# A change to a kernel

A Trainium2 kernel in Tile for eight cores. Each change is traced through the code before it is run; then its result is given, and at the end why.

## The inputs

From the reference program:

~~~python
D_MODEL = 1024
BATCH = 1
SEQ = 512
DEPTH = 1
GRID_W = 64
EPS = 1e-6
NEG_INF = -1e30
NA_HEADS = 8
NA_HEAD_DIM = 64
NA_WIN_H = 8
NA_WIN_W = 16
NA_QBLOCK_W = 16
NA_BAND_W = NA_QBLOCK_W + NA_WIN_W
NA_WIDTH = NA_HEADS * NA_HEAD_DIM
MLA_HEADS = 8
MLA_QK_NOPE = 64
MLA_QK_ROPE = 32
MLA_V_DIM = 64
MLA_Q_LORA = 256
MLA_KV_LORA = 128
MLA_QBLOCK = 128
MLA_WIDTH = MLA_HEADS * MLA_V_DIM
ROPE_THETA = 10000.0
MIX_WIDTH = NA_WIDTH + MLA_WIDTH
D_IN = 3 * NA_WIDTH + MLA_Q_LORA + MLA_KV_LORA + MLA_QK_ROPE
D_FF = 2816
kernel_name = "hybrid_na_mla_macaron_block"
_drawn_inputs = setup_float32
def setup_float32(seed: int = 0) -> dict:
    key = jax.random.key(0)
    ks = iter(jax.random.split(key, 32))
    def w(shape, fan_in):
        return jax.random.normal(next(ks), shape, jnp.float32) * (fan_in ** -0.5)
    def gain(n):
        return 1.0 + 0.05 * jax.random.normal(next(ks), (DEPTH, n), jnp.float32)
    L = DEPTH
    return {
        "x": jax.random.normal(next(ks), (BATCH, SEQ, D_MODEL), jnp.float32),
        "ffn1_pre_g": gain(D_MODEL),
        "ffn1_w_gu": w((L, D_MODEL, 2 * D_FF), D_MODEL),
        "ffn1_w_down": w((L, D_FF, D_MODEL), D_FF),
        "ffn1_post_g": gain(D_MODEL),
        "mix_pre_g": gain(D_MODEL),
        "w_in": w((L, D_MODEL, D_IN), D_MODEL),
        "na_rpb": 0.1 * jax.random.normal(next(ks), (L, NA_HEADS, 2 * NA_WIN_H - 1, 2 * NA_WIN_W - 1), jnp.float32),
        "mla_q_norm_g": gain(MLA_Q_LORA),
        "mla_w_uq": w((L, MLA_Q_LORA, MLA_HEADS * (MLA_QK_NOPE + MLA_QK_ROPE)), MLA_Q_LORA),
        "mla_kv_norm_g": gain(MLA_KV_LORA),
        "mla_w_ukv": w((L, MLA_KV_LORA, MLA_HEADS * (MLA_QK_NOPE + MLA_V_DIM)), MLA_KV_LORA),
        "na_out_norm_g": gain(NA_WIDTH),
        "mla_out_norm_g": gain(MLA_WIDTH),
        "w_out": w((L, MIX_WIDTH, D_MODEL), MIX_WIDTH),
        "mix_post_g": gain(D_MODEL),
        "ffn2_pre_g": gain(D_MODEL),
        "ffn2_w_gu": w((L, D_MODEL, 2 * D_FF), D_MODEL),
        "ffn2_w_down": w((L, D_FF, D_MODEL), D_FF),
        "ffn2_post_g": gain(D_MODEL),
    }
def setup_float32(seed=0):
    import zlib
    import numpy as np
    out = dict(_drawn_inputs(seed))
    spreads = {}
    factors = {'ffn2_post_g': 3.595}
    for name, (base, spread) in spreads.items():
        noise = np.random.default_rng([zlib.crc32(name.encode()), seed]).standard_normal(out[name].shape)
        drawn = base * np.exp(spread * noise) if base else spread * noise
        out[name] = __import__('jax').numpy.asarray(drawn.astype(out[name].dtype))
    for name, factor in factors.items():
        out[name] = (out[name] * factor).astype(out[name].dtype)
    return out
def setup_inputs():
    return {k: jnp.asarray(v).astype(jnp.bfloat16) for k, v in setup_float32(0).items()}
~~~

## The kernel

This version passes the check below. Lines that stand in the diff are not repeated here, as marked.

~~~python
import ml_dtypes
import numpy as np
import concourse.bass as bass
from concourse import mybir
S8 = ("core_a", "core_b", "hbm")
GR = [list(range(8))]
BF = mybir.dt.bfloat16
F32 = mybir.dt.float32
AF = mybir.ActivationFunctionType
OP = mybir.AluOpType
EPS = 1e-6
D, S, FF = 1024, 512, 2816
FC = FF // 8
MT = [(0, 128), (128, 128), (256, 96)]
def input_shard_spec():
    return {
        "ffn1_w_down": (None, S8, None),
        "ffn2_w_down": (None, S8, None),
        "mla_w_uq": (None, None, S8),
        "mla_w_ukv": (None, None, S8),
        "na_rpb": (None, S8, None, None),
    }
def _rope_tables():
    t = np.arange(S)
    row, col = (t % 8).astype(np.float32), (t // 8).astype(np.float32)
    inv = 1.0 / (10000.0 ** (np.arange(8, dtype=np.float32) / 8))
    ang = np.concatenate([row[:, None] * inv, col[:, None] * inv], axis=-1)
    c, s = np.cos(ang).T, np.sin(ang).T
    c2, s2 = np.concatenate([c, c]), np.concatenate([s, s])
    tk = np.concatenate([np.zeros((64, S)), c2, s2]).astype(np.float32)
    sc = 96.0 ** -0.5
    tq = np.concatenate([np.full((64, S), sc), c2 * sc, s2 * sc]).astype(np.float32)
    return tq, tk
def _consts():
    ident = np.eye(128, dtype=np.float32)
    o1024 = np.full((128, 128), 1.0 / 1024, np.float32)
    blk = np.zeros((128, 128), np.float32)
    blk[:64, :64] = 1.0 / 512
    blk[64:, 64:] = 1.0 / 512
    o256 = np.full((128, 128), 1.0 / 256, np.float32)
    o128 = np.full((128, 128), 1.0 / 128, np.float32)
    dup = np.zeros((128, 128), np.float32)
# ... lines 43 to 49 stand in the diff
        for p in range(128):
            m[b - p % 8 + 7, b, p] = 1
    return m.astype(ml_dtypes.bfloat16)
BS = [0, 8, 24, 32]
def _na_mask():
    m = np.zeros((128, 4, 32), np.float32)
    for n in range(4):
        for p in range(128):
            qc = 16 * n + p // 8
            ws = min(max(qc - 8, 0), 48)
            for i in range(32):
                kc = BS[n] + i
                if not (ws <= kc < ws + 16):
                    m[p, n, i] = -1e30
    return m
def kernel(tc, ins, outs):
# ... lines 66 to 90 stand in the diff
        G.dma_start(out=g_sb[48:56, 0:64], in_=ins["na_out_norm_g"][0].rearrange("(a b) -> a b", b=64))
        G.dma_start(out=g_sb[48:56, 64:128], in_=ins["mla_out_norm_g"][0].rearrange("(a b) -> a b", b=64))
        G.dma_start(out=g_sb[56:58, :], in_=ins["mla_q_norm_g"][0].rearrange("(a b) -> a b", b=128))
# ... lines 94 to 118 stand in the diff
        SY.dma_start(out=wuq0[:], in_=ins["mla_w_uq"][0].rearrange("(a p) c -> p a c", p=128))
        wkv0 = sb([128, 128], name="wkv0")
        SY.dma_start(out=wkv0[:], in_=ins["mla_w_ukv"][0])
        tq = sb([128, 512], F32, name="tq")
        SY.dma_start(out=tq[:], in_=tq_d[:])
        tk = sb([128, 64], F32, name="tk")
        SY.dma_start(out=tk[:], in_=tk_d[:, bass.ds(pid * 64, 64)])
        msk = sb([128, 4, 32], F32, name="msk")
        SY.dma_start(out=msk[:], in_=msk_d[:])
        rp = sb([15, 64], name="rp")
        G.memset(rp[:], 0.0)
# ... lines 130 to 296 stand in the diff
                for kt in range(8):
                    w = wkr[:, kt, :] if ci == 3 else wsh[:, kt, ci * 128 : ci * 128 + 128]
# ... lines 299 to 357 stand in the diff
            Q = sb([128, 512], name="Q")
            V.tensor_tensor(out=Q[:], in0=pq[:], in1=tq[:], op=OP.mult)
            pk = ps()
            T.matmul(pk[:], lhsT=wk[:], rhs=ckv[:], start=True, stop=False)
            T.matmul(pk[:], lhsT=ident, rhs=ag2[:, :, 3, :], start=False, stop=True)
            K = sb([128, 512], name="K")
            A.copy(out=K[:], in_=pk[:])
            pvm = ps((128, 4, 64))
            for i in range(4):
# ... lines 367 to 419 stand in the diff
~~~

## The check

Each version is built for the chip and then run in the instruction-level simulator with its race detector on. The run must end, and the outputs must be finite and agree with the reference within bounds. A version can fail by a data race, a semaphore race, a deadlock, NaN or inf, wrong values, a read of memory that it has not written, or a refusal by the build. The simulator fills memory that was never written with NaN and refuses most reads of bytes that still belong to an earlier tile. Tile gives a tile its slot at its first write; tiles of one tag take their slots in the order in which the code first writes them, while other ready work may be reordered; a deadlock over slots is found when the kernel is built. The race detector takes semaphore waits and drains, with what follows from them, as order. Queue order serves between TensorE's matmuls and transposes, except in the row-tile case below; on another engine it does not order a compute instruction's write after an earlier compute instruction's read, whatever the distance. It also counts as data races, when nothing orders them, two engines on one PSUM bank and 32-partition quadrant, reads included; two matmuls from different row tiles of one tiling mode into one bank and quadrant; and two Pool instructions in which different Q7 cores both read or both write the same 16 partitions, the cores being counted from each operand's start partition. A wait on an engine's compute instruction covers its earlier compute instructions. Most reads of SBUF or PSUM bytes last written under another tensor's name are refused, padding included.

## Change 1, to the kernel above

~~~diff
--- before.py
+++ after.py
@@ -43,7 +43,7 @@
     for m in range(64, 96):
         dup[m, m] = dup[m + 32, m] = 1
         dup[m, m + 32] = dup[m + 32, m + 32] = 1
-    return np.stack([ident, o1024, blk, o256, o128, dup], axis=1).astype(ml_dtypes.bfloat16)
+    return np.stack([o1024, blk, o256, o128, dup], axis=1).astype(ml_dtypes.bfloat16)
 def _sel():
     m = np.zeros((15, 8, 128), np.float32)
     for b in range(8):
@@ -66,25 +66,33 @@
     nc = tc.nc
     pid = nc.partition_id()
     V, A, G, T, SY = nc.vector, nc.scalar, nc.gpsimd, nc.tensor, nc.sync
+    X = mybir.AxisListType.X
     tq_np, tk_np = _rope_tables()
     tq_d = nc.inline_tensor(tq_np, name="tq_tab")
     tk_d = nc.inline_tensor(tk_np, name="tk_tab")
+    id_d = nc.inline_tensor(np.eye(128, dtype=np.float32).astype(ml_dtypes.bfloat16), name="id_tab")
     cst_d = nc.inline_tensor(_consts(), name="cst_tab")
     msk_d = nc.inline_tensor(_na_mask(), name="msk_tab")
+    sel_d = nc.inline_tensor(_sel(), name="sel_tab")
     scr = nc.dram_tensor("rpb_scr", [128, 512], BF)
-    sel_d = nc.inline_tensor(_sel(), name="sel_tab")
     with tc.tile_pool(name="sb", bufs=1) as P, tc.tile_pool(name="wk", bufs=2) as W, tc.psum_pool(name="ps", bufs=8) as PS:
         def ps(shape=(128, 512), dt=F32):
             return PS.tile(list(shape), dt, tag="ps", name="ps")
         def sb(shape, dt=BF, name=None, tag=None):
             return P.tile(list(shape), dt, name=name, tag=tag or name)
+        eps_t = sb([128, 1], F32, name="eps_t")
+        V.memset(eps_t[:], EPS)
+        zt = sb([128, 512], name="zt")
+        V.memset(zt[:], 0.0)
+        A.preload_act_table_set("natural_log_exp_and_others")
         xt = sb([128, 4, 1024], name="xt")
-        xv = ins["x"][0].rearrange("(a c) d -> c a d", a=8)
+        xv = ins["x"][0].rearrange("(a r h j) d -> h r j a d", a=8, r=8, h=2)
         for i in range(4):
-            (SY if i % 2 == 0 else A).dma_start(out=xt[:, i, :], in_=xv[16 * i : 16 * i + 16])
-        cst = sb([128, 6, 128], name="cst")
-        G.dma_start(out=cst[:], in_=cst_d[:])
-        ident, o1024, blk, o256, o128, dup = (cst[:, i, :] for i in range(6))
+            for q in range(4):
+                (SY if q % 2 == 0 else A).dma_start(out=xt[32 * q : 32 * q + 32, i, :], in_=xv[i // 2, 4 * (i % 2) + q])
+        ident_t = sb([128, 128], name="ident")
+        G.dma_start(out=ident_t[:], in_=id_d[:])
+        ident = ident_t[:]
         g_sb = sb([59, 128], name="g_sb")
         for j, nm in enumerate(["ffn1_pre_g", "ffn1_post_g", "mix_pre_g", "mix_post_g", "ffn2_pre_g", "ffn2_post_g"]):
             G.dma_start(out=g_sb[8 * j : 8 * j + 8, :], in_=ins[nm][0].rearrange("(a b) -> a b", b=128))
@@ -94,25 +102,30 @@
         G.dma_start(out=g_sb[58:59, :], in_=ins["mla_kv_norm_g"][0].rearrange("(a b) -> a b", b=128))
         wgu, wdn = {}, {}
         def load_gu(l, eng):
-            wgu[l] = sb([128, 8, 2, FC], name=f"wgu{l}")
-            src = ins[f"ffn{l}_w_gu"][0].rearrange("(kt p) (g c) -> p kt g c", p=128, g=2)
-            for kt in range(8):
-                eng.dma_start(out=wgu[l][:, kt], in_=src[:, kt, :, bass.ds(pid * FC, FC)])
+            wgu[l] = []
+            src = ins[f"ffn{l}_w_gu"][0].rearrange("(kt p) (g c) -> g p kt c", p=128, g=2)
+            for m, (o, w) in enumerate(MT):
+                t = sb([128, 2, 8, w], name=f"wgu{l}_{m}")
+                wgu[l].append(t)
+                for gi in range(2):
+                    eng.dma_start(out=t[:, gi], in_=src[gi, :, :, bass.ds(pid * FC + o, w)])
         def load_dn(l, eng):
             wdn[l] = sb([128, 3, 1024], name=f"wdn{l}")
             src = ins[f"ffn{l}_w_down"][0]
             eng.dma_start(out=wdn[l][:, 0:2, :], in_=src[0:256, :].rearrange("(a p) d -> p a d", p=128))
             eng.dma_start(out=wdn[l][0:96, 2, :], in_=src[256:352, :])
         load_gu(1, SY)
+        load_dn(1, SY)
+        cst = sb([128, 5, 128], name="cst")
+        SY.dma_start(out=cst[:], in_=cst_d[:])
+        o1024, blk, o256, o128, dup = (cst[:, i, :] for i in range(5))
         xo = sb([64, 1024], name="xo")
-        SY.dma_start(out=xo[:], in_=xv[bass.ds(pid * 8, 8)])
-        load_dn(1, SY)
+        SY.dma_start(out=xo[:], in_=ins["x"][0].rearrange("(a c) d -> c a d", a=8)[bass.ds(pid * 8, 8)])
         winv = ins["w_in"][0].rearrange("(kt p) c -> p kt c", p=128)
-        wqk = sb([128, 8, 128], name="wqk")
-        SY.dma_start(out=wqk[:, :, 0:64], in_=winv[:, :, bass.ds(pid * 64, 64)])
-        SY.dma_start(out=wqk[:, :, 64:128], in_=winv[:, :, bass.ds(pid * 64 + 512, 64)])
-        wv = sb([128, 8, 64], name="wv")
-        SY.dma_start(out=wv[:], in_=winv[:, :, bass.ds(pid * 64 + 1024, 64)])
+        wqkv = sb([128, 8, 256], name="wqkv")
+        G.memset(wqkv[:, :, 192:256], 0.0)
+        for k in range(3):
+            SY.dma_start(out=wqkv[:, :, 64 * k : 64 * k + 64], in_=winv[:, :, bass.ds(pid * 64 + 512 * k, 64)])
         wsh = sb([128, 8, 416], name="wsh")
         SY.dma_start(out=wsh[:], in_=winv[:, :, 1536:1952])
         wuq0 = sb([128, 2, 96], name="wuq0")
@@ -130,167 +143,192 @@
         G.dma_start(out=rp[:, 16:47], in_=ins["na_rpb"][0][0])
         sel = sb([15, 8, 128], name="sel")
         G.dma_start(out=sel[:], in_=sel_d[:])
-        rps = PS.tile([128, 8, 64], F32, tag="ps", name="ps")
-        for b in range(8):
-            T.matmul(rps[:, b, :], lhsT=sel[:, b, :], rhs=rp[:], start=True, stop=True)
-        rpx = sb([128, 8, 64], name="rpx")
-        A.copy(out=rpx[:], in_=rps[:])
-        G.dma_start(out=scr[:], in_=rpx[:].rearrange("p b w -> p (b w)"))
-        bias0 = sb([128, 3, 8, 32], name="bias0")
-        for di, delta in enumerate((0, 8, 16)):
-            src = bass.AP(tensor=scr, offset=31 - delta, ap=[[4095, 16], [512, 8], [64, 8], [1, 32]])
-            G.dma_start(out=bias0[:, di], in_=src)
         wo = sb([128, 8, 1024], name="wo")
         wov = ins["w_out"][0].rearrange("(h r p) d -> h p r d", h=2, p=64)
         SY.dma_start(out=wo[0:64], in_=wov[0])
         SY.dma_start(out=wo[64:128], in_=wov[1])
         load_gu(2, SY)
         load_dn(2, SY)
-        gps = ps((128, 64), BF)
-        T.transpose(gps[:, 0:59], g_sb[:], ident[0:59, 0:59])
-        gT = sb([128, 59], F32, name="gT")
-        V.tensor_copy(out=gT[:], in_=gps[:, 0:59])
-        gx = {}
-        def gexp(nm, c0, mul):
-            gx[nm] = sb([128, 8, 64], name="gx_" + nm)
-            G.tensor_scalar(out=gx[nm][:], in0=gT[:, c0 : c0 + 8].unsqueeze(2).to_broadcast([128, 8, 64]), scalar1=mul, scalar2=None, op0=OP.mult)
-        gexp("post1", 8, 0.5)
-        gexp("mixpre", 16, 1.0)
-        gexp("mixpost", 24, 1.0)
-        gexp("pre2", 32, 1.0)
-        gexp("post2", 40, 0.5)
-        gexp("out", 48, 1.0)
-        wuq = sb([128, 2, 128], name="wuq")
-        for a in range(2):
-            gs = gT[:, 56 + a : 57 + a]
-            G.tensor_scalar(out=wuq[:, a, 0:96], in0=wuq0[:, a, :], scalar1=gs, scalar2=None, op0=OP.mult)
-            G.tensor_scalar(out=wuq[:, a, 96:112], in0=wuq0[:, a, 80:96], scalar1=gs, scalar2=-1.0, op0=OP.mult, op1=OP.mult)
-            G.tensor_scalar(out=wuq[:, a, 112:128], in0=wuq0[:, a, 64:80], scalar1=gs, scalar2=None, op0=OP.mult)
-        wk = sb([128, 128], name="wkx")
-        G.memset(wk[:, 64:128], 0.0)
-        G.tensor_scalar(out=wk[:, 0:64], in0=wkv0[:, 0:64], scalar1=gT[:, 58:59], scalar2=None, op0=OP.mult)
-        wvm = sb([128, 64], name="wvm")
-        G.tensor_scalar(out=wvm[:], in0=wkv0[:, 64:128], scalar1=gT[:, 58:59], scalar2=None, op0=OP.mult)
-        wkr = sb([128, 8, 128], name="wkr")
-        G.memset(wkr[:, :, 0:64], 0.0)
-        G.tensor_copy(out=wkr[:, :, 64:96], in_=wsh[:, :, 384:416])
-        G.tensor_scalar(out=wkr[:, :, 96:112], in0=wsh[:, :, 400:416], scalar1=-1.0, scalar2=None, op0=OP.mult)
-        G.tensor_copy(out=wkr[:, :, 112:128], in_=wsh[:, :, 384:400])
-        bias = sb([128, 4, 32, 8], name="bias")
-        for n, di in enumerate((0, 1, 1, 2)):
-            G.tensor_tensor(out=bias[:, n].rearrange("p i b -> p b i"), in0=bias0[:, di], in1=msk[:, n, :].unsqueeze(1).to_broadcast([128, 8, 32]), op=OP.add)
         vn = sb([128, 7, 128], name="vn")
-        G.memset(vn[:, :, 64:128], 1.0)
+        G.memset(vn[:, :, 64:128], 0.0)
         vm = sb([128, 4, 128], name="vm")
-        G.memset(vm[:, :, 0:64], 1.0)
-        eps_t = sb([128, 1], F32, name="eps_t")
-        G.memset(eps_t[:], EPS)
-        rs1 = sb([128, 8, 512], name="rs1")
-        ag1 = sb([128, 8, 8, 64], name="ag1")
+        G.memset(vm[:, :, 0:64], 0.0)
+        rs1 = [[sb([128, 8, 128], name=f"rs1_{h}{j}") for j in range(2)] for h in range(2)]
+        rs2 = [[sb([128, 8, 128], name=f"rs2_{h}{j}") for j in range(2)] for h in range(2)]
+        ag1 = [sb([128, 8, 8, 32], name=f"ag1_{h}") for h in range(2)]
+        ag3 = [sb([128, 8, 8, 32], name=f"ag3_{h}") for h in range(2)]
         ag2 = sb([128, 8, 4, 64], name="ag2")
         a2a = sb([128, 8, 64], name="a2a")
-        ag3 = sb([128, 8, 8, 64], name="ag3")
-        rs2 = sb([128, 8, 512], name="rs2")
-        fin = sb([64, 8, 1024], name="fin")
-        def rstd_of(ms, width, name, eng_out=F32):
+        fin = [sb([32, 8, 1024], name=f"fin_{h}") for h in range(2)]
+        recvs = [t for g in (*rs1, *rs2, ag1, ag3, fin) for t in g] + [ag2, a2a]
+        def rstd_of(ms, width, scale=1.0, tag="rst"):
             l = W.tile([128, width], F32, tag="lnt", name="lnt")
-            A.activation(l[:], ms, AF.Ln, bias=eps_t[:], scale=1.0)
-            r = sb([128, width], F32, name=name)
+            A.activation(l[:], ms, AF.Ln, bias=eps_t[:], scale=scale)
+            r = W.tile([128, width], F32, tag=tag, name=tag)
             A.activation(r[:], l[:], AF.Exp, scale=-0.5)
             return r
-        with tc.collective(replica_groups=GR, sems=7, shared_outs=[t[:] for t in (rs1, ag1, ag2, a2a, ag3, rs2, fin)]) as cc:
-            def allgather(k, dst, src):
-                inc = cc.remote_dma_broadcast_einops(dst, src, remote_sem=cc.sems[k], repeat="R p f -> S p R f")
-                cc.wait_inc(cc.sems[k], inc, acquire=[dst])
-            def alltoall(k, dst, src):
-                inc = cc.remote_dma_broadcast_einops(dst, src, remote_sem=cc.sems[k], rearrange="R p S f -> S p R f")
-                cc.wait_inc(cc.sems[k], inc, acquire=[dst])
-            def ffn(l, rhs_of, part):
-                pg = [ps() for _ in MT]
-                pu = [ps() for _ in MT]
-                for kt in range(8):
-                    r = rhs_of(kt)
-                    for gi, pp in ((0, pg), (1, pu)):
-                        for m, (o, w) in enumerate(MT):
-                            T.matmul(pp[m][0:w, :], lhsT=wgu[l][:, kt, gi, o : o + w], rhs=r, start=kt == 0, stop=kt == 7)
-                act = sb([128, 3, 512], name=f"act{l}", tag="act")
+        wps = ps()
+        for _ in range(11):
+            T.matmul(wps[:], lhsT=zt[:, 0:128], rhs=zt[:], start=True, stop=True)
+        with tc.collective(replica_groups=GR, sems=16, shared_outs=[t[:] for t in recvs]) as cc:
+            slots = iter(cc.sems)
+            def allgather(dst, src):
+                sem = next(slots)
+                inc = cc.remote_dma_broadcast_einops(dst, src, remote_sem=sem, repeat="R p f -> S p R f")
+                cc.wait_inc(sem, inc, acquire=[dst])
+            def alltoall(dst, src):
+                sem = next(slots)
+                inc = cc.remote_dma_broadcast_einops(dst, src, remote_sem=sem, rearrange="R p S f -> S p R f")
+                cc.wait_inc(sem, inc, acquire=[dst])
+            def ffn_gu(l, h, rhs_of):
+                act = sb([128, 3, 256], name=f"act{l}_{h}", tag=f"act_{h}")
                 for m, (o, w) in enumerate(MT):
-                    sg = W.tile([128, 512], BF, tag="sg", name="sg")
-                    A.activation(sg[0:w, :], pg[m][0:w, :], AF.Silu)
-                    V.tensor_tensor(out=act[0:w, m, :], in0=pu[m][0:w, :], in1=sg[0:w, :], op=OP.mult)
-                for dt in range(8):
-                    po = ps()
-                    for m, (o, w) in enumerate(MT):
-                        T.matmul(po[:], lhsT=wdn[l][0:w, m, dt * 128 : dt * 128 + 128], rhs=act[0:w, m, :], start=m == 0, stop=m == 2)
-                    dst = part[:, :, dt, :]
-                    srcv = po[:].rearrange("p (s t) -> p s t", t=64)
-                    if dt % 2 == 0:
-                        A.copy(out=dst, in_=srcv)
+                    p_ = ps((128, 2, 256))
+                    for gi in range(2):
+                        for kt in range(8):
+                            T.matmul(p_[0:w, gi, :], lhsT=wgu[l][m][:, gi, kt, :], rhs=rhs_of(kt), start=kt == 0, stop=kt == 7)
+                    sg = W.tile([128, 256], BF, tag="sg", name="sg")
+                    last = A.activation(sg[0:w, :], p_[0:w, 0, :], AF.Silu)
+                    V.tensor_tensor(out=act[0:w, m, :], in0=p_[0:w, 1, :], in1=sg[0:w, :], op=OP.mult)
+                return act, last
+            def ffn_down(l, h, act, recv):
+                for j in range(2):
+                    part = sb([128, 8, 4, 32], name=f"part{l}_{h}{j}", tag=f"part_{h}{j}")
+                    for d2 in range(2):
+                        po = ps((128, 2, 256))
+                        for e in range(2):
+                            dt = 4 * j + 2 * d2 + e
+                            for m, (o, w) in enumerate(MT):
+                                T.matmul(po[:, e, :], lhsT=wdn[l][0:w, m, dt * 128 : dt * 128 + 128], rhs=act[0:w, m, :], start=m == 0, stop=m == 2)
+                        dst = part[:, :, 2 * d2 : 2 * d2 + 2, :].rearrange("p s e t -> p e s t")
+                        srcv = po[:].rearrange("p e (s t) -> p e s t", t=32)
+                        if d2 == 0:
+                            A.copy(out=dst, in_=srcv)
+                        else:
+                            V.tensor_copy(out=dst, in_=srcv)
+                    alltoall(recv[j][:], part[:].rearrange("p s a t -> p s (a t)"))
+            def gb(c0, n, w):
+                return gT[:, c0 : c0 + n].unsqueeze(2).to_broadcast([128, n, w])
+            def bc(r, n, w):
+                return r.unsqueeze(1).to_broadcast([128, n, w])
+            def stats(parts, w):
+                ms = ps((128, w))
+                k = 0
+                for src, n in parts:
+                    sq = W.tile([128, n, w], BF, tag="sq", name="sq")
+                    A.activation(sq[:], src, AF.Square)
+                    for e in range(n):
+                        T.matmul(ms[:], lhsT=o1024, rhs=sq[:, e, :], start=k == 0, stop=k == 7)
+                        k += 1
+                return rstd_of(ms[:], w)
+            def post_add(parts, w, gcol, hprev, name):
+                fg = W.tile([128, 8, w], F32, tag="fg", name="fg")
+                k = 0
+                for src, n in parts:
+                    V.tensor_tensor(out=fg[:, k : k + n, :], in0=src, in1=gb(gcol + k, n, w), op=OP.mult)
+                    k += n
+                rs = stats(parts, w)
+                V.tensor_tensor(out=fg[:], in0=fg[:], in1=bc(rs[:], 8, w), op=OP.mult)
+                hh = sb([128, 8, w], F32, name=name)
+                V.tensor_tensor(out=hh[:], in0=fg[:], in1=hprev, op=OP.add)
+                return hh
+            def reduce_own(recv):
+                out = []
+                for j in range(2):
+                    f = ps((128, 4, 32))
+                    for r in range(8):
+                        T.matmul(f[:].rearrange("p a t -> p (a t)"), lhsT=ident, rhs=recv[j][:, r, :], start=r == 0, stop=r == 7)
+                    out.append((f[:], 4))
+                return out
+            gT = sb([128, 59], F32, name="gT")
+            gps = ps((128, 64), BF)
+            T.transpose(gps[:, 0:59], g_sb[:], ident[0:59, 0:59])
+            V.tensor_copy(out=gT[:], in_=gps[:, 0:59])
+            V.tensor_scalar(out=gT[:, 8:16], in0=gT[:, 8:16], scalar1=0.5, scalar2=None, op0=OP.mult)
+            V.tensor_scalar(out=gT[:, 40:48], in0=gT[:, 40:48], scalar1=0.5, scalar2=None, op0=OP.mult)
+            ss = sb([128, 4], F32, name="ss")
+            dg = sb([128, 4, 128], name="dg")
+            xn = sb([128, 8, 512], name="xn")
+            rstds = []
+            for h in range(2):
+                for u in range(2):
+                    i = 2 * h + u
+                    junk = W.tile([128, 1024], BF, tag="junk", name="junk")
+                    if u == 0:
+                        A.activation(junk[:], xt[:, i, :], AF.Square, accum_out=ss[:, i : i + 1])
                     else:
-                        V.tensor_copy(out=dst, in_=srcv)
-            def stats8(src, name):
-                sq = W.tile([128, 8, 64], BF, tag="sq", name="sq")
-                A.activation(sq[:], src, AF.Square)
-                ms = ps((128, 64))
-                for dt in range(8):
-                    T.matmul(ms[:], lhsT=o1024, rhs=sq[:, dt, :], start=dt == 0, stop=dt == 7)
-                return rstd_of(ms[:], 64, name)
-            def bc(r):
-                return r[:].unsqueeze(1).to_broadcast([128, 8, 64])
-            def reduce_own(recv):
-                f = ps()
-                for r in range(8):
-                    T.matmul(f[:], lhsT=ident, rhs=recv[:, r, :], start=r == 0, stop=r == 7)
-                return f[:].rearrange("p (a t) -> p a t", t=64)
-            def post_add(f, gname, hprev, name):
-                rs = stats8(f, "rs_" + name)
-                fg = W.tile([128, 8, 64], F32, tag="fg", name="fg")
-                V.tensor_tensor(out=fg[:], in0=f, in1=gx[gname][:], op=OP.mult)
-                V.tensor_tensor(out=fg[:], in0=fg[:], in1=bc(rs), op=OP.mult)
-                h = sb([128, 8, 64], F32, name=name)
-                V.tensor_tensor(out=h[:], in0=fg[:], in1=hprev[:], op=OP.add)
-                return h
-            def pre_norm(h, gname, name):
-                rs = stats8(h[:], "rs_" + name)
-                hg = W.tile([128, 8, 64], F32, tag="fg", name="hg")
-                V.tensor_tensor(out=hg[:], in0=h[:], in1=gx[gname][:], op=OP.mult)
-                hn = sb([128, 8, 64], name=name)
-                V.tensor_tensor(out=hn[:], in0=hg[:], in1=bc(rs), op=OP.mult)
-                return hn
-            ss = sb([128, 4], F32, name="ss")
-            for i in range(4):
-                junk = W.tile([128, 1024], BF, tag="junk", name="junk")
-                if i % 2 == 0:
-                    A.activation(junk[:], xt[:, i, :], AF.Square, accum_out=ss[:, i : i + 1])
-                else:
-                    V.scalar_tensor_tensor(out=junk[:], in0=xt[:, i, :], scalar=1.0, in1=xt[:, i, :], op0=OP.mult, op1=OP.mult, accum_out=ss[:, i : i + 1])
-            lx = sb([128, 4], F32, name="lx")
-            A.activation(lx[:], ss[:], AF.Ln, bias=eps_t[:], scale=1.0 / 1024)
-            rx = sb([128, 4], F32, name="rx")
-            A.activation(rx[:], lx[:], AF.Exp, scale=-0.5)
-            dg = sb([128, 4, 128], name="dg")
-            for i in range(4):
-                V.tensor_scalar(out=dg[:, i, :], in0=ident, scalar1=rx[:, i : i + 1], scalar2=None, op0=OP.mult)
-            xn = sb([128, 8, 512], name="xn")
-            for dt in range(8):
-                p_ = ps()
-                for i in range(4):
-                    T.matmul(p_[:, i * 128 : i * 128 + 128], lhsT=xt[:, i, dt * 128 : dt * 128 + 128], rhs=dg[:, i, :], start=True, stop=True)
-                if dt % 2 == 0:
-                    A.activation(xn[:, dt, :], p_[:], AF.Copy, scale=gT[:, dt : dt + 1])
-                else:
-                    V.tensor_scalar(out=xn[:, dt, :], in0=p_[:], scalar1=gT[:, dt : dt + 1], scalar2=None, op0=OP.mult)
-            part1 = sb([128, 8, 8, 64], name="part1", tag="part")
-            ffn(1, lambda kt: xn[:, kt, :], part1)
-            alltoall(0, rs1[:], part1[:].rearrange("p s a t -> p s (a t)"))
+                        V.scalar_tensor_tensor(out=junk[:], in0=xt[:, i, :], scalar=1.0, in1=xt[:, i, :], op0=OP.mult, op1=OP.mult, accum_out=ss[:, i : i + 1])
+                rx = rstd_of(ss[:, 2 * h : 2 * h + 2], 2, 1.0 / 1024, "rx")
+                for u in range(2):
+                    V.tensor_scalar(out=dg[:, 2 * h + u, :], in0=ident, scalar1=rx[:, u : u + 1], scalar2=None, op0=OP.mult)
+                for d2 in range(4):
+                    p_ = ps((128, 2, 256))
+                    for e in range(2):
+                        for u in range(2):
+                            T.matmul(p_[:, e, u * 128 : u * 128 + 128], lhsT=xt[:, 2 * h + u, (2 * d2 + e) * 128 : (2 * d2 + e) * 128 + 128], rhs=dg[:, 2 * h + u, :], start=True, stop=True)
+                    for e in range(2):
+                        dt = 2 * d2 + e
+                        if e == 0:
+                            lastx = A.activation(xn[:, dt, 256 * h : 256 * h + 256], p_[:, e, :], AF.Copy, scale=gT[:, dt : dt + 1])
+                        else:
+                            V.tensor_scalar(out=xn[:, dt, 256 * h : 256 * h + 256], in0=p_[:, e, :], scalar1=gT[:, dt : dt + 1], scalar2=None, op0=OP.mult)
+                if h == 0:
+                    act_a, _ = ffn_gu(1, 0, lambda kt: xn[:, kt, 0:256])
+            act_b, last = ffn_gu(1, 1, lambda kt: xn[:, kt, 256:512])
+            with tc.issue_after(last.ins):
+                A.preload_act_table_set("natural_log_exp_and_others")
+            ffn_down(1, 0, act_a, rs1[0])
+            ffn_down(1, 1, act_b, rs1[1])
             xp = ps((128, 8, 64), BF)
             for dt in range(8):
                 T.transpose(xp[:, dt, :], xo[:, dt * 128 : dt * 128 + 128], ident[0:64, 0:64])
             xT = sb([128, 8, 64], F32, name="xT")
             V.tensor_copy(out=xT[:], in_=xp[:])
-            h1 = post_add(reduce_own(rs1), "post1", xT, "h1")
-            hn1 = pre_norm(h1, "mixpre", "hn1")
-            allgather(1, ag1[:].rearrange("p r a t -> p r (a t)"), hn1[:].rearrange("p a t -> p (a t)"))
+            gxo = sb([128, 8, 64], name="gxo")
+            G.tensor_copy(out=gxo[:], in_=gb(48, 8, 64))
+            wuq = sb([128, 2, 128], name="wuq")
+            for a in range(2):
+                gs = gT[:, 56 + a : 57 + a]
+                G.tensor_scalar(out=wuq[:, a, 0:96], in0=wuq0[:, a, :], scalar1=gs, scalar2=None, op0=OP.mult)
+                G.tensor_scalar(out=wuq[:, a, 96:112], in0=wuq0[:, a, 80:96], scalar1=gs, scalar2=-1.0, op0=OP.mult, op1=OP.mult)
+                G.tensor_scalar(out=wuq[:, a, 112:128], in0=wuq0[:, a, 64:80], scalar1=gs, scalar2=None, op0=OP.mult)
+            wk = sb([128, 128], name="wkx")
+            G.memset(wk[:, 64:128], 0.0)
+            G.tensor_scalar(out=wk[:, 0:64], in0=wkv0[:, 0:64], scalar1=gT[:, 58:59], scalar2=None, op0=OP.mult)
+            wvm = sb([128, 64], name="wvm")
+            G.tensor_scalar(out=wvm[:], in0=wkv0[:, 64:128], scalar1=gT[:, 58:59], scalar2=None, op0=OP.mult)
+            wkr = sb([128, 8, 128], name="wkr")
+            G.memset(wkr[:, :, 0:64], 0.0)
+            G.tensor_copy(out=wkr[:, :, 64:96], in_=wsh[:, :, 384:416])
+            G.tensor_scalar(out=wkr[:, :, 96:112], in0=wsh[:, :, 400:416], scalar1=-1.0, scalar2=None, op0=OP.mult)
+            G.tensor_copy(out=wkr[:, :, 112:128], in_=wsh[:, :, 384:400])
+            rps = ps((128, 8, 64))
+            for b in range(8):
+                T.matmul(rps[:, b, :], lhsT=sel[:, b, :], rhs=rp[:], start=True, stop=True)
+            rpx = sb([128, 8, 64], name="rpx")
+            A.copy(out=rpx[:], in_=rps[:])
+            G.dma_start(out=scr[:], in_=rpx[:].rearrange("p b w -> p (b w)"))
+            bias0 = sb([128, 3, 8, 32], name="bias0")
+            for di, delta in enumerate((0, 8, 16)):
+                src = bass.AP(tensor=scr, offset=31 - delta, ap=[[4095, 16], [512, 8], [64, 8], [1, 32]])
+                SY.dma_start(out=bias0[:, di], in_=src)
+            bias = sb([128, 4, 32, 8], name="bias")
+            for n, di in enumerate((0, 1, 1, 2)):
+                G.tensor_tensor(out=bias[:, n].rearrange("p i b -> p b i"), in0=bias0[:, di], in1=msk[:, n, :].unsqueeze(1).to_broadcast([128, 8, 32]), op=OP.add)
+            qT = sb([64, 8, 64], name="qT")
+            kT = sb([64, 8, 64], name="kT")
+            vT = sb([64, 8, 64], name="vT")
+            h1, hn1 = [], sb([128, 8, 64], name="hn1")
+            for h in range(2):
+                hh = post_add(reduce_own(rs1[h]), 32, 8, xT[:, :, 32 * h : 32 * h + 32], f"h1_{h}")
+                h1.append(hh)
+                rs = stats([(hh[:], 8)], 32)
+                hg = W.tile([128, 8, 32], F32, tag="hg", name="hg")
+                V.tensor_tensor(out=hg[:], in0=hh[:], in1=gb(16, 8, 32), op=OP.mult)
+                hs = sb([128, 8, 32], name=f"hs_{h}")
+                V.tensor_tensor(out=hs[:], in0=hg[:], in1=bc(rs[:], 8, 32), op=OP.mult)
+                allgather(ag1[h][:].rearrange("p r a t -> p r (a t)"), hs[:].rearrange("p a t -> p (a t)"))
+                V.tensor_copy(out=hn1[:, :, 32 * h : 32 * h + 32], in_=hs[:])
             lat = sb([128, 4, 64], name="lat")
             plat = ps((128, 4, 64))
             for ci in range(4):
@@ -299,59 +337,63 @@
                     T.matmul(plat[:, ci, :], lhsT=w, rhs=hn1[:, kt, :], start=kt == 0, stop=kt == 7)
             sql = sb([128, 3, 64], name="sql")
             A.activation(sql[:], plat[:, 0:3, :], AF.Square)
+            krt = sb([128, 64], name="krt")
+            V.tensor_tensor(out=krt[:], in0=plat[:, 3, :], in1=tk[:], op=OP.mult)
             msl = ps((128, 2, 64))
             T.matmul(msl[:, 0, :], lhsT=o256, rhs=sql[:, 0, :], start=True, stop=False)
             T.matmul(msl[:, 0, :], lhsT=o256, rhs=sql[:, 1, :], start=False, stop=True)
             T.matmul(msl[:, 1, :], lhsT=o128, rhs=sql[:, 2, :], start=True, stop=True)
-            rl = rstd_of(msl[:].rearrange("p a t -> p (a t)"), 128, "rl")
-            V.tensor_tensor(out=lat[:, 0:2, :], in0=plat[:, 0:2, :], in1=rl[:, 0:64].unsqueeze(1).to_broadcast([128, 2, 64]), op=OP.mult)
-            V.tensor_tensor(out=lat[:, 2, :], in0=plat[:, 2, :], in1=rl[:, 64:128], op=OP.mult)
-            krt = sb([128, 64], name="krt")
-            V.tensor_tensor(out=krt[:], in0=plat[:, 3, :], in1=tk[:], op=OP.mult)
             pkr = ps((128, 64))
             T.matmul(pkr[:], lhsT=dup, rhs=krt[:], start=True, stop=True)
+            rl = rstd_of(msl[:].rearrange("p a t -> p (a t)"), 128, tag="rl")
             V.tensor_copy(out=lat[:, 3, :], in_=pkr[:])
-            allgather(2, ag2[:].rearrange("p r a t -> p r (a t)"), lat[:].rearrange("p a t -> p (a t)"))
+            V.tensor_tensor(out=lat[:, 0:2, :], in0=plat[:, 0:2, :], in1=bc(rl[:, 0:64], 2, 64), op=OP.mult)
+            V.tensor_tensor(out=lat[:, 2, :], in0=plat[:, 2, :], in1=rl[:, 64:128], op=OP.mult)
+            allgather(ag2[:].rearrange("p r a t -> p r (a t)"), lat[:].rearrange("p a t -> p (a t)"))
+            for h in range(2):
+                pz = ps((128, 2, 256))
+                for g in range(2):
+                    for kt in range(8):
+                        T.matmul(pz[:, g, :], lhsT=wqkv[:, kt, 128 * g : 128 * g + 128], rhs=ag1[h][:, :, kt, :], start=kt == 0, stop=kt == 7)
+                sl = slice(32 * h, 32 * h + 32)
+                A.activation(qT[:, :, sl], pz[0:64, 0, :].rearrange("p (r t) -> p r t", t=32), AF.Copy, scale=0.125)
+                V.tensor_copy(out=kT[:, :, sl], in_=pz[64:128, 0, :].rearrange("p (r t) -> p r t", t=32))
+                A.copy(out=vT[:, :, sl], in_=pz[0:64, 1, :].rearrange("p (r t) -> p r t", t=32))
+            qf, kf, vf = (t[:].rearrange("p r t -> p (r t)") for t in (qT, kT, vT))
+            nmx = sb([128, 4], F32, name="nmx")
+            nsm = sb([128, 4], F32, name="nsm")
+            pna = sb([128, 4, 256], name="pna")
+            spn = []
+            for n2 in range(2):
+                s_ = ps((128, 2, 256))
+                spn.append(s_)
+                for e in range(2):
+                    n = 2 * n2 + e
+                    T.matmul(s_[:, e, :], lhsT=ident, rhs=bias[:, n].rearrange("p i b -> p (i b)"), start=True, stop=False)
+                    T.matmul(s_[:, e, :], lhsT=qf[:, 128 * n : 128 * n + 128], rhs=kf[:, 8 * BS[n] : 8 * BS[n] + 256], start=False, stop=True)
+            pv = ps((128, 7, 64), BF)
+            for g in range(7):
+                T.transpose(pv[:, g, :], vf[:, g * 64 : g * 64 + 128], ident[0:64, 0:64])
+            for n2 in range(2):
+                s_ = spn[n2]
+                V.tensor_reduce(out=nmx[:, 2 * n2 : 2 * n2 + 2], in_=s_[:], axis=X, op=OP.max, negate=True)
+                for e in range(2):
+                    n = 2 * n2 + e
+                    A.activation(pna[:, n, :], s_[:, e, :], AF.Exp, bias=nmx[:, n : n + 1], accum_out=nsm[:, n : n + 1])
+            V.tensor_copy(out=vn[:, :, 0:64], in_=pv[:])
+            nrc = sb([128, 4], F32, name="nrc")
+            ptp = [ps((128, 4, 128), BF) for _ in range(2)]
+            ptn = sb([128, 8, 128], name="ptn")
+            for n2 in range(2):
+                V.reciprocal(nrc[:, 2 * n2 : 2 * n2 + 2], nsm[:, 2 * n2 : 2 * n2 + 2])
+                for e in range(2):
+                    n = 2 * n2 + e
+                    V.tensor_scalar(out=pna[:, n, :], in0=pna[:, n, :], scalar1=nrc[:, n : n + 1], scalar2=None, op0=OP.mult)
+                    for b in range(2):
+                        T.transpose(ptp[n2][:, 2 * e + b, :], pna[:, n, b * 128 : b * 128 + 128], ident)
+                A.copy(out=ptn[:, 4 * n2 : 4 * n2 + 4, :], in_=ptp[n2][:])
             ckv = sb([128, 512], name="ckv", tag="dg")
             V.tensor_copy(out=ckv[:].rearrange("p (r t) -> p r t", t=64), in_=ag2[:, :, 2, :])
-            pqk = ps()
-            for kt in range(8):
-                T.matmul(pqk[:], lhsT=wqk[:, kt, :], rhs=ag1[:, :, kt, :], start=kt == 0, stop=kt == 7)
-            qT = sb([64, 512], name="qT")
-            kT = sb([64, 512], name="kT")
-            A.activation(qT[:], pqk[0:64, :], AF.Copy, scale=0.125)
-            V.tensor_copy(out=kT[:], in_=pqk[64:128, :])
-            pvT = ps((64, 512))
-            for kt in range(8):
-                T.matmul(pvT[:], lhsT=wv[:, kt, :], rhs=ag1[:, :, kt, :], start=kt == 0, stop=kt == 7)
-            vT = sb([64, 512], name="vT")
-            V.tensor_copy(out=vT[:], in_=pvT[:])
-            pv = ps((128, 7, 64), BF)
-            for g in range(7):
-                T.transpose(pv[:, g, :], vT[:, g * 64 : g * 64 + 128], ident[0:64, 0:64])
-            V.tensor_copy(out=vn[:, :, 0:64], in_=pv[:])
-            nmx = sb([128, 4], F32, name="nmx")
-            pna = sb([128, 4, 256], name="pna")
-            for n in range(4):
-                s_ = ps((128, 256))
-                T.matmul(s_[:], lhsT=ident, rhs=bias[:, n].rearrange("p i b -> p (i b)"), start=True, stop=False)
-                T.matmul(s_[:], lhsT=qT[:, 128 * n : 128 * n + 128], rhs=kT[:, 8 * BS[n] : 8 * BS[n] + 256], start=False, stop=True)
-                V.reduce_max(out=nmx[:, n : n + 1], in_=s_[:], axis=mybir.AxisListType.X, negate=True)
-                A.activation(pna[:, n, :], s_[:], AF.Exp, bias=nmx[:, n : n + 1])
-            ptp = ps((128, 8, 128), BF)
-            for n in range(4):
-                for b in range(2):
-                    T.transpose(ptp[:, 2 * n + b, :], pna[:, n, b * 128 : b * 128 + 128], ident)
-            ptn = sb([128, 8, 128], name="ptn")
-            V.tensor_copy(out=ptn[:], in_=ptp[:])
-            pon = ps((128, 4, 128))
-            for n in range(4):
-                for b in range(2):
-                    T.matmul(pon[:, n, :], lhsT=vn[:, BS[n] // 8 + 2 * b, :], rhs=ptn[:, 2 * n + b, :], start=b == 0, stop=b == 1)
-            O = sb([128, 8, 64], name="O")
-            rcn = W.tile([64, 512], F32, tag="fg", name="rcn")
-            V.reciprocal(rcn[:], pon[64:128].rearrange("p n q -> p (n q)"))
-            V.tensor_tensor(out=O[0:64].rearrange("p a t -> p (a t)"), in0=pon[0:64].rearrange("p n q -> p (n q)"), in1=rcn[:], op=OP.mult)
             pq = ps()
             for a in range(2):
                 T.matmul(pq[:], lhsT=wuq[:, a, :], rhs=ag2[:, :, a, :], start=a == 0, stop=a == 1)
@@ -367,53 +409,90 @@
                 T.matmul(pvm[:, i, :], lhsT=ckv[:, 128 * i : 128 * i + 128], rhs=wvm[:], start=True, stop=True)
             V.tensor_copy(out=vm[:, :, 64:128], in_=pvm[:])
             nmm = sb([128, 4], F32, name="nmm")
+            smm = sb([128, 4], F32, name="smm")
+            rmm = sb([128, 4], F32, name="rmm")
             PT = sb([128, 4, 512], name="PT", tag="xt")
+            sms = []
             for qt in range(4):
                 s_ = ps()
                 T.matmul(s_[:], lhsT=Q[:, qt * 128 : qt * 128 + 128], rhs=K[:], start=True, stop=True)
-                V.reduce_max(out=nmm[:, qt : qt + 1], in_=s_[:], axis=mybir.AxisListType.X, negate=True)
-                pm = W.tile([128, 512], BF, tag="pm", name="pm")
-                A.activation(pm[:], s_[:], AF.Exp, bias=nmm[:, qt : qt + 1])
+                sms.append(s_)
+            pms = []
+            for qt in range(4):
+                c = slice(qt, qt + 1)
+                V.reduce_max(out=nmm[:, c], in_=sms[qt][:], axis=X, negate=True)
+                pm = sb([128, 512], name=f"pm{qt}")
+                pms.append(pm)
+                A.activation(pm[:], sms[qt][:], AF.Exp, bias=nmm[:, c], accum_out=smm[:, c])
+            for qt in range(4):
+                c = slice(qt, qt + 1)
+                pm = pms[qt]
+                V.reciprocal(rmm[:, c], smm[:, c])
+                V.tensor_scalar(out=pm[:], in0=pm[:], scalar1=rmm[:, c], scalar2=None, op0=OP.mult)
                 tp = ps((128, 4, 128), BF)
                 for kt in range(4):
                     T.transpose(tp[:, kt, :], pm[:, kt * 128 : kt * 128 + 128], ident)
-                V.tensor_copy(out=PT[:, :, qt * 128 : qt * 128 + 128], in_=tp[:])
-            pom = ps()
+                if qt % 2 == 0:
+                    V.tensor_copy(out=PT[:, :, qt * 128 : qt * 128 + 128], in_=tp[:])
+                else:
+                    A.copy(out=PT[:, :, qt * 128 : qt * 128 + 128], in_=tp[:])
+            po = ps()
+            T.matmul(po[:], lhsT=zt[:, 0:128], rhs=zt[:], start=True, stop=False)
+            for n in range(4):
+                for b in range(2):
+                    T.matmul(po[:, 128 * n : 128 * n + 128], lhsT=vn[:, BS[n] // 8 + 2 * b, :], rhs=ptn[:, 2 * n + b, :], start=False, stop=False, skip_group_check=True)
             for kt in range(4):
-                T.matmul(pom[:], lhsT=vm[:, kt, :], rhs=PT[:, kt, :], start=kt == 0, stop=kt == 3)
-            rcm = W.tile([128, 512], F32, tag="fg", name="rcm")
-            V.reciprocal(rcm[64:128, :], pom[0:64, :])
-            V.tensor_tensor(out=O[64:128].rearrange("p a t -> p (a t)"), in0=pom[64:128, :], in1=rcm[64:128, :], op=OP.mult)
-            alltoall(3, a2a[:], O[:])
+                T.matmul(po[:], lhsT=vm[:, kt, :], rhs=PT[:, kt, :], start=False, stop=kt == 3, skip_group_check=True)
+            O = sb([128, 8, 64], name="O")
+            V.tensor_copy(out=O[:].rearrange("p a t -> p (a t)"), in_=po[:])
+            alltoall(a2a[:], O[:])
             sqo = sb([128, 8, 64], name="sqo")
             V.tensor_tensor(out=sqo[:], in0=a2a[:], in1=a2a[:], op=OP.mult)
             mso = ps((128, 64))
             for r in range(8):
                 T.matmul(mso[:], lhsT=blk, rhs=sqo[:, r, :], start=r == 0, stop=r == 7)
-            ro = rstd_of(mso[:], 64, "ro")
-            og = W.tile([128, 8, 64], F32, tag="fg", name="og")
-            V.tensor_tensor(out=og[:], in0=a2a[:], in1=gx["out"][:], op=OP.mult)
+            og = sb([128, 8, 64], name="og")
+            V.tensor_tensor(out=og[:], in0=a2a[:], in1=gxo[:], op=OP.mult)
+            ro = rstd_of(mso[:], 64, tag="rl")
             on = sb([128, 8, 64], name="on")
-            V.tensor_tensor(out=on[:], in0=og[:], in1=bc(ro), op=OP.mult)
-            pmx = ps((128, 8, 64))
-            for dt in range(8):
-                for r in range(8):
-                    T.matmul(pmx[:, dt, :], lhsT=wo[:, r, dt * 128 : dt * 128 + 128], rhs=on[:, r, :], start=r == 0, stop=r == 7)
-            h2 = post_add(pmx[:], "mixpost", h1, "h2")
-            hn2 = pre_norm(h2, "pre2", "hn2")
-            allgather(4, ag3[:].rearrange("p r a t -> p r (a t)"), hn2[:].rearrange("p a t -> p (a t)"))
-            part2 = sb([128, 8, 8, 64], name="part2", tag="part")
-            ffn(2, lambda kt: ag3[:, :, kt, :], part2)
-            alltoall(5, rs2[:], part2[:].rearrange("p s a t -> p s (a t)"))
-            h3 = post_add(reduce_own(rs2), "post2", h2, "h3")
-            h3b = sb([128, 8, 64], name="h3b")
-            V.tensor_copy(out=h3b[:], in_=h3[:])
-            pf = ps((64, 1024), BF)
-            for dt in range(8):
-                T.transpose(pf[:, dt * 128 : dt * 128 + 128], h3b[:, dt, :], ident)
-            ot = sb([64, 1024], name="ot", tag="xo")
-            V.tensor_copy(out=ot[:], in_=pf[:])
-            allgather(6, fin[:], ot[:])
-            ov = outs[0][0].rearrange("(a r j) d -> r j a d", a=8, r=8)
-            for r in range(8):
-                (SY if r % 2 == 0 else A).dma_start(out=ov[r], in_=fin[:, r, :])
+            V.tensor_tensor(out=on[:], in0=og[:], in1=bc(ro[:], 8, 64), op=OP.mult)
+            pieces = []
+            for j in range(2):
+                pmx = ps((128, 4, 64))
+                for e in range(4):
+                    dt = 4 * j + e
+                    for r in range(8):
+                        T.matmul(pmx[:, e, :], lhsT=wo[:, r, dt * 128 : dt * 128 + 128], rhs=on[:, r, :], start=r == 0, stop=r == 7)
+                pieces.append(pmx)
+            h2 = []
+            for h in range(2):
+                sl = slice(32 * h, 32 * h + 32)
+                hh = post_add([(p_[:, :, sl], 4) for p_ in pieces], 32, 24, h1[h][:], f"h2_{h}")
+                h2.append(hh)
+                rs = stats([(hh[:], 8)], 32)
+                hg = W.tile([128, 8, 32], F32, tag="hg", name="hg")
+                V.tensor_tensor(out=hg[:], in0=hh[:], in1=gb(32, 8, 32), op=OP.mult)
+                hs = sb([128, 8, 32], name=f"hs2_{h}")
+                V.tensor_tensor(out=hs[:], in0=hg[:], in1=bc(rs[:], 8, 32), op=OP.mult)
+                allgather(ag3[h][:].rearrange("p r a t -> p r (a t)"), hs[:].rearrange("p a t -> p (a t)"))
+            acts = []
+            for h in range(2):
+                act, last = ffn_gu(2, h, lambda kt: ag3[h][:, :, kt, :])
+                acts.append(act)
+            with tc.issue_after(last.ins):
+                A.preload_act_table_set("natural_log_exp_and_others")
+            for h in range(2):
+                ffn_down(2, h, acts[h], rs2[h])
+            ov = outs[0][0].rearrange("(a r h j) d -> h j a r d", a=8, r=8, h=2)
+            for h in range(2):
+                h3 = post_add(reduce_own(rs2[h]), 32, 40, h2[h][:], f"h3_{h}")
+                h3b = sb([128, 8, 32], name=f"h3b_{h}")
+                V.tensor_copy(out=h3b[:], in_=h3[:])
+                pf = ps((32, 1024), BF)
+                for dt in range(8):
+                    T.transpose(pf[:, dt * 128 : dt * 128 + 128], h3b[:, dt, :], ident)
+                ot = sb([32, 1024], name=f"ot_{h}", tag="xo" if h == 0 else "ot1")
+                V.tensor_copy(out=ot[:], in_=pf[:])
+                allgather(fin[h][:], ot[:])
+                for j in range(4):
+                    (SY if j % 2 == 0 else A).dma_start(out=ov[h, j], in_=fin[h][8 * j : 8 * j + 8])
~~~

### Trace

1. The hunks, in order.
   - `_consts` drops `ident`; it now comes from `id_d` in its own tile.
   - Setup: `eps_t` and `zt` are written first, a table preload is added, and `xt` is loaded in 16 pieces.
   - Weights: `wgu[l]` becomes three tiles, `wqk` and `wv` become `wqkv` (256 columns, the last 64 zeroed), and `load_dn` moves.
   - Receives: `rs1`, `rs2`, `ag1`, `ag3` and `fin` are split by token half, and `sems` goes from 7 to 16.
   - FFN, pre-norms and post-adds run per half of 32 tokens per core. The `gx_*` tiles go, except `gxo`.
   - Attention: softmax is normalised before the transposes, and one bank `po` accumulates both branches.
   - Output: `fin[h]` is stored by `ov[h, j]`.

2. Token order in `xt`. With a=8, r=8, h=2, j=4, `xv[i // 2, 4 * (i % 2) + q]` is [4, 8, 1024], which fills 32 partitions. For i=0, q=0, partition 8j+a holds token 64a+j. For i=3, q=3, h=1 and r=7. Column 128u+32q+8j+a within a half equals 32r+8j+a. This matches `srcv ... t=32`, with s as the core. `xo` keeps position 32h+8j+a, so `xT[:, :, 32 * h : 32 * h + 32]` is the matching half.

3. Is each semaphore slot used once? The calls are rs1 4, ag1 2, ag2 1, a2a 1, ag3 2, rs2 4 and fin 2, which makes 16 against `sems=16`. `recvs` has 4+4+2+2+2+2 = 16 tensors. Every transfer has its own `next(slots)`, so no wait can be met by another transfer's increment.

4. PSUM groups. In `ffn_gu`, `p_` is 2×256 fp32, one bank. The gi=1 `start` clears bits only after the gi=0 group has all its terms, so nothing is lost. `ffn_down` and `pmx` follow the same sequence. `p_[0:w]` with w=96 is read only at `0:w`, and `act[0:w, 2]` likewise.

5. Does `po` accumulate correctly? `T.matmul(po[:], lhsT=zt[:, 0:128], rhs=zt[:], start=True` writes zeros over all 512 columns and sets their bits. The Trainium skill's PSUM page says a matmul without `first_mm` then adds. `vn[:, :, 64:128]` and `vm[:, :, 0:64]` are zero, so NA lands on partitions 0-63 and MLA on 64-127. Both softmaxes are already scaled by `nrc` and `rmm`. The values hold.

6. Operands and writers.
   - GpSimd reads `gT`, `wuq0`, `wkv0`, `wsh`, `bias0` and `msk`, all SBUF.
   - In `post_add`, `in0=src` is the one PSUM input and `gb(...)` is SBUF.
   - `wqkv` 192:256 comes from the memset and 0:192 from three DMAs.
   - `qT`, `kT` and `vT` get both 32-column halves before `qf`, `kf` and `vf` are read.
   - `bias0` now loads on SY from `scr`, which a G DMA writes. Different queues give no order, but neither did one queue; Tile's dependency on `scr` must supply the wait in both versions. The printed lines do not show its form.

7. Can eight `ps` slots lock? The widest stretch is four `sms` tiles plus `tp`. Each `sms` tile ends at its `Exp`, which needs no later slot. The `spn` pair, `pv` and the `ptp` pair make five. `wps` has no reader and frees after its matmuls. No cycle appears.

8. Does SBUF still hold? `fin` was [64, 8, 1024], 16384 bytes per partition. It is now two [32, 8, 1024] tiles of 16384 each. A tile on fewer partitions still takes its bytes on all 128, so this adds 16384. The sum must be formed.

9. Passing version, bytes per partition.
   - Inputs and weights: wgu 22528, wdn 12288, xt 8192, cst 1536, g_sb 256, xo 2048, wqk and wv 3072, wsh 6656, the tiles wuq0 through sel 5632, rpx and bias0 2560, wo 16384: 81152.
   - gT 236, gx 6144, the tiles wuq through wkr 2944, bias 2048, vn and vm 2816: 95340.
   - Receives 32768+5120+16384: 149612.
   - act 3072, part 8192, dg 1024, xn 8192: 170092.
   - xT and h1-h3 8192; hn1, hn2, lat, sql, krt 3072; rstd tiles 2048; qT, kT, vT 3072; pna and ptn 4096; Q and K 2048; O, sqo, on 3072; h3b 1024: 196716.
   - Pool W, two buffers: lnt 1024, sg 2048, sq 2048, fg 4096, junk 4096, pm 2048, making 15360.
   - Total about 212076, leaving out a few tiny tiles and padding.

10. Changes to that sum.
    - P grows: zt +1024, wqkv +1024, fin +16384, four pm tiles +4096, og +1024, ot1 +2048, and hs, hs2 and hn1 against hn1 and hn2 +1024.
    - P shrinks: gx −5120, rstd tiles −2048. The `ident` split is even.
    - W: pm −2048, sg −1024, sq −1024, fg −2048, hg +2048, rst, rl and rx +1344.
    - Net +16704, so about 228780.

11. Against the limit: the Trainium skill's SBUF page gives 224 KiB active and about 208 KiB (212992) usable once the 16 KiB descriptor scratch is reserved. The kernel still issues GpSimd DMAs, which use that scratch. The old total sits some 900 bytes under 212992; the new one is about 15.8 KiB over. The reuses `tag="xt"`, `tag="dg"`, `tag="xo"` and those of the `act` and `part` tags are already in the sum, and all other P tiles have distinct names at `bufs=1`. Only if the scratch were not reserved would 228780 fit 229376, barely.

12. Remaining places. `ov[h, j]` is [8, 8, 1024] against `fin[h][8 * j : 8 * j + 8]`, same shape. `pf` is 2048 bytes, one bank. `part` and `act` tags recur for l=2 after their l=1 readers. These hold.

13. Weighing. The arithmetic, order and semaphores trace clean; the space sum does not. Space is settled at build, before any run, so the forecast is a refusal for lack of SBUF. The doubt left is whether the pool may use the reserved 16 KiB.

Verdict before the run: the build refuses it (chance of passing: 29 in 100).

### Result

The version was refused by the build.

~~~text
ValueError: Not enough space for pool "sb" with 211.375 kb per partition, max_allocated=0 in MemoryType.SB. There was 207.8740234375 kb per partition left
Pool allocated at kernel.py:94
~~~

## Why change 1 failed

Another version passed the same check. Against the failing version:

~~~diff
--- before.py
+++ after.py
@@ -159,7 +159,7 @@
         ag3 = [sb([128, 8, 8, 32], name=f"ag3_{h}") for h in range(2)]
         ag2 = sb([128, 8, 4, 64], name="ag2")
         a2a = sb([128, 8, 64], name="a2a")
-        fin = [sb([32, 8, 1024], name=f"fin_{h}") for h in range(2)]
+        fin = [sb([128, 8, 256], name=f"fin_{h}") for h in range(2)]
         recvs = [t for g in (*rs1, *rs2, ag1, ag3, fin) for t in g] + [ag2, a2a]
         def rstd_of(ms, width, scale=1.0, tag="rst"):
             l = W.tile([128, width], F32, tag="lnt", name="lnt")
@@ -442,7 +442,7 @@
                 for b in range(2):
                     T.matmul(po[:, 128 * n : 128 * n + 128], lhsT=vn[:, BS[n] // 8 + 2 * b, :], rhs=ptn[:, 2 * n + b, :], start=False, stop=False, skip_group_check=True)
             for kt in range(4):
-                T.matmul(po[:], lhsT=vm[:, kt, :], rhs=PT[:, kt, :], start=False, stop=kt == 3, skip_group_check=True)
+                T.matmul(po[:], lhsT=vm[:, kt, :], rhs=PT[:, kt, :], start=False, stop=kt == 3, skip_group_check=kt < 3)
             O = sb([128, 8, 64], name="O")
             V.tensor_copy(out=O[:].rearrange("p a t -> p (a t)"), in_=po[:])
             alltoall(a2a[:], O[:])
@@ -488,11 +488,13 @@
                 h3 = post_add(reduce_own(rs2[h]), 32, 40, h2[h][:], f"h3_{h}")
                 h3b = sb([128, 8, 32], name=f"h3b_{h}")
                 V.tensor_copy(out=h3b[:], in_=h3[:])
-                pf = ps((32, 1024), BF)
+                pf = ps((128, 256), BF)
                 for dt in range(8):
-                    T.transpose(pf[:, dt * 128 : dt * 128 + 128], h3b[:, dt, :], ident)
-                ot = sb([32, 1024], name=f"ot_{h}", tag="xo" if h == 0 else "ot1")
+                    q = dt // 2
+                    T.transpose(pf[32 * q : 32 * q + 32, (dt % 2) * 128 : (dt % 2) * 128 + 128], h3b[:, dt, :], ident)
+                ot = sb([128, 256], name=f"ot_{h}")
                 V.tensor_copy(out=ot[:], in_=pf[:])
                 allgather(fin[h][:], ot[:])
-                for j in range(4):
-                    (SY if j % 2 == 0 else A).dma_start(out=ov[h, j], in_=fin[h][8 * j : 8 * j + 8])
+                for q in range(4):
+                    for j in range(4):
+                        (SY if j % 2 == 0 else A).dma_start(out=ov[h, j][:, :, 256 * q : 256 * q + 256], in_=fin[h][32 * q + 8 * j : 32 * q + 8 * j + 8])
~~~

The message sets pool `"sb"` at 211.375 kb per partition against 207.8740234375 kb left, so that pool alone is about 3.5 kb too large.

The rule is a skill page's and the message bears it out: about 208 KiB per partition is usable. By the language's allocation rule, a tile on fewer partitions still reserves its bytes on all 128.

`fin = [sb([32, 8, 1024], name=f"fin_{h}") for h in range(2)]` halves the partitions, not the row: 8×1024×2 = 16384 bytes per tile, 32768 for two. The passing kernel's single `fin = sb([64, 8, 1024], name="fin")` took 16384. `tag="xo" if h == 0 else "ot1"` adds 2048. The four `pm` tiles, `zt`, wider `wqkv` and `og` add 7168, and the `hs` tiles 1024 net. The dropped `gx` and norm tiles return 7168. The pool rises from about 196716 to about 216172 bytes; the message's figure is 216448.

The repair cures it. `fin = [sb([128, 8, 256], name=f"fin_{h}") for h in range(2)]` needs 4096 bytes each and saves 24576. `ot = sb([128, 256], name=f"ot_{h}")` saves 1024 more, leaving about 186.4 KiB in the pool. The reshaped `pf` and the store loop only follow that layout. The one other differing line, with `skip_group_check=kt < 3`, sizes no tile; whether step 5's group would have run without it is not shown.

On a chip. The build refuses this version, so no program exists and nothing reaches a chip.

The trace in hindsight. Steps 8 to 11 decided it. The itemised sum in steps 9 and 10 recounts correctly; its `sb` share, 216172 bytes, is within 276 of the message's 216448, the difference being the small tiles and the padding it left out.

One false step, 11: "about 15.8 KiB over". The excess over 212992 is 15788 bytes, which is 15.4 KiB.

The result settles the doubt in step 13: the reserved 16 KiB is not available to the pool. It also shows `sb` failing by itself, before the other SBUF pool is counted. Step 6 left the wait on `scr` to unprinted dependency handling, and step 7's slot count was never tested, since the build stopped first; not run in this version, though the passing version keeps those lines.

To carry over. When a change splits an SBUF tile into pieces along the partition dimension, count each piece's full row bytes again, since fewer partitions save nothing. With a kernel already near 208 KiB, re-add the pool in bytes.
